# A change to a kernel

A Trainium2 kernel in Tile. Each change is traced through the code before it is run; then its result is given, and at the end why.

## The inputs

From the reference program:

~~~python
D_MODEL = 1024
BATCH = 1
SEQ = 512
DEPTH = 2
GRID_W = 64
CTX_LEN = 256
N_MIXERS = 3
Q_BLOCK = 128
ROPE_THETA = 10000.0
NORM_EPS = 1e-6
N_MOD = 6
MLA_HEADS = 8
MLA_Q_LORA = 512
MLA_KV_LORA = 256
MLA_NOPE = 128
MLA_ROPE = 64
MLA_V = 128
CONV_WIDTH = 3
CONV_DIM = D_MODEL
GQA_HEADS = 16
GQA_KV_HEADS = 8
GQA_HEAD_DIM = 128
MOE_GROUPS = 4
MOE_EXPERTS_PER_GROUP = 8
MOE_EXPERTS = MOE_GROUPS * MOE_EXPERTS_PER_GROUP
MOE_TOP_K = 2
MOE_FF = 512
MOE_BLOCK = 128
kernel_name = "hybrid_mla_conv_gqa_hier_moe_dit"
~~~

The reference program's inputs, by name, type and shape:

~~~text
x: float32 [1, 512, 1024]
c: float32 [1, 1024]
ctx: float32 [1, 256, 1024]
c_ctx: float32 [1024]
w_mod: float32 [2, 1024, 6144]
b_mod: float32 [2, 6144]
norm_mix_g: float32 [2, 1024]
norm_ffn_g: float32 [2, 1024]
mla_w_dq: float32 [1, 1024, 512]
mla_g_q: float32 [1, 512]
mla_w_uq: float32 [1, 512, 1536]
mla_w_dkv: float32 [1, 1024, 320]
mla_g_kv: float32 [1, 256]
mla_w_ukv: float32 [1, 256, 2048]
mla_w_o: float32 [1, 1024, 1024]
conv_w_in: float32 [1, 1024, 3072]
conv_w: float32 [1, 3, 1024]
conv_w_out: float32 [1, 1024, 1024]
gqa_w_qkv: float32 [0, 1024, 4096]
gqa_q_norm_g: float32 [0, 128]
gqa_k_norm_g: float32 [0, 128]
gqa_w_o: float32 [0, 2048, 1024]
moe_w_group: float32 [2, 1024, 4]
moe_b_group: float32 [2, 4]
moe_w_expert: float32 [2, 1024, 32]
moe_b_expert: float32 [2, 32]
moe_w_gate: float32 [2, 32, 1024, 512]
moe_w_up: float32 [2, 32, 1024, 512]
moe_w_down: float32 [2, 32, 512, 1024]
final_norm_g: float32 [1024]
~~~

## The kernel

This version passes the check below. Parts that the changes do not touch are left out, as marked.

~~~python
from contextlib import ExitStack
import numpy as np
import concourse.bass as bass
import concourse.tile as tile
from concourse import mybir
from concourse._compat import with_exitstack
F32 = mybir.dt.float32
F32R = mybir.dt.float32r
BF16 = mybir.dt.bfloat16
I32 = mybir.dt.int32
AF = mybir.ActivationFunctionType
ALU = mybir.AluOpType
AX = mybir.AxisListType.X
PSUM = bass.MemoryType.PSUM
P = 128
D = 1024
SEQ = 512
CTX = 256
NKEY = CTX + SEQ
# ... lines 20 to 26 left out
EXPERTS = 32
# ... lines 28 to 34 left out
NTAB = 5
C_ID = 0
C_IOTA = C_ID + P
C_PIDX = C_IOTA + SEQ
# ... lines 39 to 46 left out
C_SINQ = C_COSQ + SEQ
C_PERM = C_SINQ + SEQ
C_ALL = C_PERM + P
def _constants():
    pos = np.arange(SEQ)
# ... lines 52 to 57 left out
    k[:, C_IOTA:C_IOTA + SEQ] = np.arange(SEQ)
# ... lines 59 to 67 left out
    for r in range(P):
        a, lo, i = (r % ROPE) // 32, (r % 32) < half, r % half
        k[r, C_COSQ:C_COSQ + SEQ] = cos[a, :, i]
        k[r, C_SINQ:C_SINQ + SEQ] = -sin[a, :, i] if lo else sin[a, :, i]
# ... lines 72 to 74 left out
def backbone(ctx: ExitStack, tc: tile.TileContext, A, out):
    nc = tc.nc
    sync, act, dve, pool, pe = nc.sync, nc.scalar, nc.vector, nc.gpsimd, nc.tensor
    keep = ctx.enter_context(tc.tile_pool(name="keep", bufs=1))
    xq = ctx.enter_context(tc.tile_pool(name="xq", bufs=2))
    oz = ctx.enter_context(tc.tile_pool(name="oz", bufs=4))
    ws = ctx.enter_context(tc.tile_pool(name="ws", bufs=6))
# ... lines 82 to 87 left out
    def split(hi, lo, src, lo_engine=dve):
        act.copy(hi, src)
        lo_engine.tensor_sub(lo, src, hi.bitcast(F32))
    def mm3(o, ah, al, bh, bl, first, last):
        pe.matmul(o, ah, bh, start=first, stop=False)
        pe.matmul(o, ah, bl, start=False, stop=False)
        pe.matmul(o, al, bh, start=False, stop=last)
    st_kv = ExitStack()
    kv = st_kv.enter_context(tc.tile_pool(name="kv", bufs=1))
    st_c = ExitStack()
    cp_ = st_c.enter_context(tc.tile_pool(name="start", bufs=1))
# ... lines 99 to 104 left out
        act.activation(cond[:, :, r], craw[:, r, :], AF.Silu)
    lat = keep.tile([P, 8], F32, name="lat")
    dve.tensor_copy(lat, cond[:, :, 0])
    bcol, gcol = {}, {}
    def load_columns(l, pool_, eng):
        bcol[l] = pool_.tile([P, 6, 8], F32, name=f"bcol{l}{pool_.name}")
        gcol[l] = pool_.tile([P, 2, 8], F32, name=f"gcol{l}{pool_.name}")
        eng.dma_start(bcol[l], A["b_mod"][l].rearrange("(v p j) -> p v j", v=6, p=P))
        eng.dma_start(gcol[l][:, 0], A["norm_mix_g"][l].rearrange("(p j) -> p j", p=P))
        eng.dma_start(gcol[l][:, 1], A["norm_ffn_g"][l].rearrange("(p j) -> p j", p=P))
    def load_x(name, after_first=lambda: None):
        b = [xblk(f"{name}{i}") for i in range(2)]
        xs = [b[t // 2][:, t % 2 * D:(t % 2 + 1) * D] for t in range(4)]
        for t in range(4):
            sync.dma_start(xs[t], A["x"][0, t * P:(t + 1) * P])
            if t == 0:
                after_first()
        return xs
    kc = keep.tile([P, C_KEEP], F32, name="kc")
    x0 = load_x("xa", lambda: sync.dma_start(kc, A["consts"][:, :C_KEEP]))
    ident = kc[:, C_ID:C_ID + P]
    iota = kc[:, C_IOTA:C_IOTA + SEQ]
    i8 = kc[:, C_I8:C_I8 + PER]
    ones = keep.tile([P, P], F32, name="ones")
    dve.memset(ones, 1.0)
    nrm = keep.tile([P, 32], F32, name="nrm")
    cw = keep.tile([P, 3, 8], F32, name="cw")
    ones_b = keep.tile([P, P], BF16, name="ones_b")
# ... lines 133 to 140 stand in the diff
        sync.dma_start(wt, A["w_mod"][l].rearrange("(p j) f -> p j f", j=8)[:, j, g * TILE:(g + 1) * TILE])
        return wt.rearrange("k (v p h q) -> k v h p q", v=2, p=P, h=2)
    def mod_product(mps, mv, j, first, last):
        for i in range(4):
            pe.matmul(mps[32 * i:32 * i + 32, :], cond[:, j, :], mv[:, i // 2, i % 2],
                      start=first, stop=last, tile_position=(0, 32 * i))
    def mod_finish(psum, macc, l, g):
        nr = 2 if (l, g) == (0, 0) else 1
        tps = psum.tile([P, 4, P], F32, tag="s1", name=f"mtp{l}{g}")
        for q in range(4):
            pe.transpose(tps[:, q, :], macc[:, :, q], ident)
        tv = tps.rearrange("p q (v h s) -> p v h q s", v=2, h=2)
        for r in range(nr):
            dve.tensor_add(
                mcol[:, l, 2 * g:2 * g + 2, r, :].rearrange("p v (h q) -> p v h q", h=2),
                tv[:, :, :, :, r],
                bcol[l][:, 2 * g:2 * g + 2, :].rearrange("p v (h q) -> p v h q", h=2))
        for v in range(2):
            mod_gain(l, 2 * g + v, nr)
    def mod_gain(l, v, nr):
        if v in (1, 4):
            for r in range(nr):
                c = mcol[:, l, v, r, :]
                dve.scalar_tensor_tensor(c, c, 1.0, gcol[l][:, 0 if v == 1 else 1, :], op0=ALU.add, op1=ALU.mult)
    def mod_steps(psum, wacc, l, v, h, blk, by_pool):
# ... lines 166 to 170 left out
        def step(j):
            w, c = mv[j // 4][:, j % 4], lat[:, j:j + 1]
            if j == 0:
                act.activation(wacc, w, AF.Identity, scale=c)
            elif by_pool:
# ... lines 176 to 179 left out
                pool.tensor_add(wacc, wacc, w)
            else:
                dve.scalar_tensor_tensor(wacc, w, c, wacc, op0=ALU.mult, op1=ALU.add)
        def finish():
            ps = psum.tile([P, 8], F32, tag="s1", name=f"mps{l}{v}{h}")
            wv = wacc.rearrange("k (p j) -> k p j", j=8)
            hs = slice(64 * h, 64 * h + 64)
            for j in range(8):
                pe.matmul(ps[hs, j:j + 1], wv[:, :, j], ones[:, :1], start=True, stop=True, tile_position=(0, 64 * h))
            dve.tensor_add(mcol[hs, l, v, 0, :], ps[hs], bcol[l][hs, v, :])
# ... lines 190 to 192 left out
    def diag_rows(diag, col, engine=dve):
        engine.tensor_mul(diag.rearrange("k (p j) -> k p j", j=8),
                       ident.unsqueeze(2).to_broadcast([P, P, 8]),
                       col.unsqueeze(1).to_broadcast([P, P, 8]))
    def rstd_of(sp, ss, n, dim, name, within=None):
        if within is None:
            v, s, r, t = (sp.tile([P, n], F32, tag=f"r{k}{n}", bufs=4 if k == "r" else 2, name=name + k) for k in "vsrt")
# ... lines 200 to 203 left out
        dve.reciprocal(r, s)
        dve.tensor_mul(t, r, r)
        dve.tensor_mul(t, t, v)
        dve.tensor_scalar(t, t, -0.5, 1.5, op0=ALU.mult, op1=ALU.add)
        dve.tensor_mul(r, r, t)
        return r
    def sq_sum(dst, src, width, junk):
        act.activation(junk[:, :width], src, AF.Square, accum_out=dst)
    def norms(srcs, junk):
        r = []
        def start():
            act.activation(nrm[:, 31:], ones[:, :1], AF.Sqrt)
        def root(i):
            v = rstd_of(None, nrm[:, 10 * i:10 * i + 2], 2, D, "", nrm[:, 10 * i + 2:])
            r.extend(v[:, k:k + 1] for k in range(2))
        def step(i):
            at = 10 * (i // 2) + i % 2
            sq_sum(nrm[:, at:at + 1], srcs[i], D, junk(i))
            if i == 2:
                root(0)
        return r, start, step, lambda: root(1)
    def keep_clock(psum, tag, n, name, after=None):
        ps = psum.tile([P, 512], F32, tag=tag, name=f"idle{name}")
        if after is not None:
            pe.matmul(ps[:, :P], ones, after, start=True, stop=True)
        for i in range(n):
            pe.matmul(ps, ones_b, ones_b.unsqueeze(1).to_broadcast([P, 4, P]), start=True, stop=True)
    def transposed(tp, src):
        v = src.rearrange("t (p j) -> t j p", j=8)
        for j in range(8):
            pe.transpose(tp[j // 4][:, j % 4, :], v[:, j, :], ident)
    STEPS = SEQ // SLOTS + 1
    gates = {(l, e, i): None for l in range(DEPTH) for e in range(EXPERTS) for i in range(4)}
    downs = {}
    def load_gates(l, n, big):
        e, h, w = n // 4, n % 4 // 2, ("moe_w_gate", "moe_w_up")[n % 2]
        if e < EXPERTS:
            b = (ozblk if n % 11 in (2, 3) else big)(f"gu{l}_{n}", F32).rearrange("p (j f) -> p j f", j=4)
            sync.dma_start(b, A[w][l, e].rearrange("(p j) f -> p j f", j=8)[:, 4 * h:4 * h + 4, :])
            gates[l, e, n % 4] = b
    def load_down(l, e):
        if e < EXPERTS:
            downs[l, e] = []
            for h in range(2):
                b = wblk(f"d{l}_{e}_{h}").rearrange("p (q f) -> p q f", q=2)
                sync.dma_start(b, A["moe_w_down"][l, e][256 * h:256 * h + 256].rearrange("(q p) f -> p q f", q=2))
                downs[l, e].append(b)
    def wo_half(w, nm, dh, rawblk, blk):
        wv = w.rearrange("(k p) f -> p k f", p=P)
        raws, hi, lo, steps = [], [], [], []
        def load():
            for kh in range(2):
                raw = rawblk(f"wo{nm}{dh}{kh}")
                sync.dma_start(raw.rearrange("p (k f) -> p k f", k=4),
                               wv[:, 4 * kh:4 * kh + 4, dh * 512:(dh + 1) * 512])
                raws.append(raw)
        def make(kh, k):
            if k == 0:
                hi.append(blk(f"woh{nm}{dh}{kh}", F32R))
                lo.append(blk(f"wol{nm}{dh}{kh}", F32R))
            s = slice(k * 512, (k + 1) * 512)
            split(hi[kh][:, s], lo[kh][:, s], raws[kh][:, s], pool if k % 2 else dve)
        for kh in range(2):
            for k in range(4):
                steps.append(lambda kh=kh, k=k: make(kh, k))
        return load, steps, hi, lo
    def out_projection(psum, sp, l, hi, lo, halves, x, big, within, per_tile):
# ... lines 271 to 274 left out
        for dh in range(2):
            wh, wl = halves[dh]
            for t in range(4):
                ps = psum.tile([P, 512], F32, tag="s1", name=f"op{l}{dh}{t}")
                for k in range(8):
                    s = slice(k % 4 * 512, (k % 4 + 1) * 512)
                    mm3(ps, hi(k)[:, t * P:(t + 1) * P], lo(k)[:, t * P:(t + 1) * P],
                        wh[k // 4][:, s], wl[k // 4][:, s], k == 0, k == 7)
                    within(dh, t, k)
                if n == 0:
                    for h in range(2):
                        gps = psum.tile([P, 512], F32, tag="s1", name=f"g1ps{l}{h}")
                        pe.matmul(gps, ones, diag[:, h * 512:(h + 1) * 512], start=True, stop=True)
                        act.copy(g1[:, h * 512:(h + 1) * 512], gps)
                    diag_rows(diag, mcol[:, l, 5, 0, :], pool)
                if n == 3:
                    gps = psum.tile([P, 512], F32, tag="s1", name=f"g2ps{l}")
                    for h in range(2):
                        pe.matmul(gps[64 * h:64 * h + 64, :], ones[:, :64], diag[:, h * 512:(h + 1) * 512],
                                  start=True, stop=True, tile_position=(0, 64 * h))
                    act.copy(diag[:, :512], gps)
                n += 1
                dve.tensor_mul(ps, ps, g1[:, dh * 512:(dh + 1) * 512])
                xs = x[t][:, dh * 512:(dh + 1) * 512]
                dve.tensor_add(xs, xs, ps)
                per_tile(dh, t)
        return diag[:, :512]
    def router_parts(psum, sp, l, x, big):
        NL = GROUPS + EXPERTS
        wr = sp.tile([P, 8, NL], F32, tag="wr", name=f"wr{l}")
        sync.dma_start(wr[:, :, :GROUPS], A["moe_w_group"][l].rearrange("(p j) f -> p j f", j=8))
        sync.dma_start(wr[:, :, GROUPS:], A["moe_w_expert"][l].rearrange("(p j) f -> p j f", j=8))
        bias = sp.tile([P, NL], F32, tag="bge", name=f"bge{l}")
        sync.dma_start(bias[:, :GROUPS], A["moe_b_group"][l].partition_broadcast(P))
        sync.dma_start(bias[:, GROUPS:], A["moe_b_expert"][l].partition_broadcast(P))
        lg = sp.tile([P, 4, NL], F32, tag="lg", name=f"lg{l}")
        shr = sp.tile([P, NL], F32, tag="shr", name=f"shr{l}")
        rs_ = sp.tile([P, 4, 8], F32, tag="rs", name=f"rs{l}")
        hold = {}
        tb = big(f"rtmp{l}")
        dve.memset(tb[:, :1], 0.0)
        fparts = [big(f"fp{l}{i}", BF16).rearrange("p (w f) -> p w f", w=4) for i in range(3)]
        def part(t, w):
            return (fparts[t][:, w] if t < 3 else fparts[w][:, 3]).rearrange("k (j p) -> k j p", j=8)
        def weights():
            ps = psum.tile([P, NL], F32, tag="s1", name=f"shp{l}")
            for j in range(8):
                pe.matmul(ps[:NL, 0:1], wr[:, j, :], mcol[:, l, 3, 0, j:j + 1], start=j == 0, stop=j == 7)
            dg = sp.tile([P, NL], F32, tag="shd", name=f"shd{l}")
            act.copy(dg[:NL, 0:1], ps[:NL, 0:1])
            dve.tensor_scalar_mul(dg[:NL], ident[:NL, :NL], dg[:NL, 0:1])
            for j in range(8):
                dve.tensor_scalar_mul(wr[:, j, :], wr[:, j, :], mcol[:, l, 4, 0, j:j + 1])
            hold["dg"] = dg
        def shifts():
            dg = hold["dg"]
            ps = psum.tile([P, NL], F32, tag="s1", name=f"shb{l}")
            pe.matmul(ps, ones[:NL, :], dg[:NL], start=True, stop=True)
            act.copy(shr, ps)
        def square(t):
            if t == 0:
                hold["xn"] = big(f"xn{l}").rearrange("p (b f) -> p b f", b=2)
                hold["fT"] = tb[:, D:].rearrange("p (j t) -> p j t", j=8)
            sq_sum(rs_[:, t, 0:1], x[t], D, hold["xn"][:, t % 2])
        def root(t):
            hold["r", t] = rstd_of(None, rs_[:, t, 0:1], 1, D, "", rs_[:, t, 1:])
        def scaled(t):
            dve.tensor_scalar_mul(hold["xn"][:, t % 2], x[t], hold["r", t])
        def parts_of(t, w):
            v = hold["xn"][:, t % 2].rearrange("k (p j) -> k j p", j=8)
            act.copy(part(t, w), v)
            if w < 2:
                (dve if w and t < 2 else pool).tensor_sub(v, v, part(t, w))
        def turn(t):
            hold[t] = [psum.tile([P, 4, P], F32, tag="s1", name=f"ftp{l}{t}{h}") for h in range(2)]
            transposed(hold[t], x[t])
        def turned(t):
            tp, fT = hold[t], hold["fT"]
            act.copy(fT[:, :4], tp[0])
            dve.tensor_copy(fT[:, 4:], tp[1])
        def logits(t):
            fT = hold["fT"]
            ps = psum.tile([P, P], F32, tag="s1", name=f"lgp{l}{t}")
            for j in range(8):
                pe.matmul(ps[:NL], wr[:, j, :], fT[:, j, :], start=j == 0, stop=j == 7)
            lT = hold["lT", t] = sp.tile([P, P], F32, tag="lT", bufs=2, name=f"lT{l}{t}")
            act.copy(lT[:NL], ps[:NL])
        def logits_turn(t):
            lT = hold["lT", t]
            pt = hold["pt", t] = psum.tile([P, NL], F32, tag="s1", name=f"lgt{l}{t}")
# ... lines 365 to 369 left out
        def route():
# ... lines 371 to 380 left out
            def wide(v, w):
                return v.unsqueeze(2).to_broadcast([P, v.shape[1], w])
# ... lines 383 to 394 left out
            ie = i8.unsqueeze(1).to_broadcast([P, 4 * GROUPS, PER])
            ig = i8[:, :GROUPS].unsqueeze(1).to_broadcast([P, 4, GROUPS])
# ... lines 397 to 401 left out
            keep_clock(psum, "s1", 18, f"a{l}")
            cmp = new(EXPERTS, STEPS)[:1]
            th, tw = new(STEPS)[:1], new(STEPS)[:1]
            dve.tensor_scalar(th, iota[:1, :STEPS], SLOTS / 2, SLOTS / 2, op0=ALU.mult, op1=ALU.add)
            dve.tensor_scalar(tw, iota[:1, :STEPS], float(SLOTS), -float(SLOTS), op0=ALU.mult, op1=ALU.add)
# ... lines 407 to 420 left out
            bt = bias.unsqueeze(1).to_broadcast([P, 4, NL])
# ... lines 422 to 431 left out
            keep_clock(psum, "s1", 12, f"q{l}", q.rearrange("p a b -> p (a b)"))
# ... lines 433 to 443 left out
            asg = sp.tile([P, 4, EXPERTS], BF16, tag="asg", name=f"asg{l}")
            ghe = gh.unsqueeze(3).to_broadcast([P, 4, GROUPS, PER])
            dve.tensor_mul(asg.rearrange("p t (g e) -> p t g e", g=GROUPS), deep(q), ghe)
            pp = psum.tile([P, 4, EXPERTS], F32, tag="s1", name=f"pp{l}")
            for t in range(4):
                for u in range(t + 1):
                    pe.matmul(pp[:, t, :], tri_b if u == t else ones_b, asg[:, u, :], start=u == 0, stop=u == t)
            cp = psum.tile([1, EXPERTS], F32, tag="s1", name=f"cp{l}")
            for u in range(4):
                pe.matmul(cp, ones_b[:, :1], asg[:, u, :], start=u == 0, stop=u == 3)
            keep_clock(psum, "s1", 10, f"b{l}")
# ... lines 455 to 459 left out
            p1 = new(4, EXPERTS)
            dve.scalar_tensor_tensor(p1, pp, 1.0, asg, op0=ALU.add, op1=ALU.mult)
            dve.tensor_scalar_add(posm, p1, -1.0)
            cs = new(EXPERTS)[:1]
            act.copy(cs, cp)
            def rest():
                dve.tensor_tensor(cmp, cs.unsqueeze(2).to_broadcast([1, EXPERTS, STEPS]),
                                  th.unsqueeze(1).to_broadcast([1, EXPERTS, STEPS]), op=ALU.is_gt)
# ... lines 468 to 479 left out
                for n in range(3):
                    dve.tensor_copy(R[:, :, :, 2 + n], left)
                    if n < 2:
                        dve.tensor_sub(left, left, R[:, :, :, 2 + n])
                act.activation(cs, cs, AF.Silu)
            return rest
        return square, root, scaled, parts_of, turn, turned, logits, logits_turn, logits_out, route, part, weights, shifts, exp_tables
    def moe(l, x, big, part, weights, gain, start, step, ahead=lambda i: None):
        with ExitStack() as st:
            psum = st.enter_context(tc.tile_pool(name=f"mps{l}", bufs=1, space=PSUM))
            mp = st.enter_context(tc.tile_pool(name=f"mp{l}", bufs=1))
# ... lines 491 to 498 left out
            tab = mp.tile([P, EXPERTS + 2, 2], F32, name=f"tab{l}")
            tabh = mp.tile([P, EXPERTS, 2], F32, name=f"tabh{l}")
            sel = mp.tile([P, 2], F32, name=f"sel{l}")
            NB = 2
            def onehot(pos, first, nb, tag):
                pt = mp.tile([P, 4, nb, SLOTS], BF16, tag=f"pt{nb}", bufs=nb, name=f"pt{l}_{tag}")
                dve.tensor_tensor(pt, pos.unsqueeze(3).to_broadcast([P, 4, nb, SLOTS]),
                                  iota[:, first:first + SLOTS].unsqueeze(1).unsqueeze(1).to_broadcast([P, 4, nb, SLOTS]),
                                  op=ALU.is_equal)
                return pt
            def table(pt, r, nb, c0, tag, n=SLOTS):
                tb = psum.tile([P, nb, NTAB], F32, tag="xt", name=f"tb{l}_{tag}")
# ... lines 511 to 519 left out
            def fetch(pt, dst, js, tag, evac=True, bank="xt", lists=range(NB)):
                ns = slice(lists[0] * SLOTS, (lists[-1] + 1) * SLOTS)
                xt = psum.tile([P, len(js), ns.stop - ns.start], F32, tag=bank, name=f"xt{l}_{tag}_{js[0]}")
                for t in range(4):
                    for w in range(3):
                        for j in js:
                            pe.matmul(xt[:, j - js[0], :], part(t, w)[:, j, :], pt[:, t].rearrange("p i s -> p (i s)")[:, ns],
                                      start=j == js[0] and t == 0 and w == 0, stop=j == js[-1] and t == 3 and w == 2)
                def out_():
# ... lines 529 to 531 left out
                if not evac:
                    return out_
                out_()
# ... lines 535 to 546 left out
            def h_T(n, tag, sl=sl, hT=hT):
                c = FF * n // P
                tp = psum.tile([P, 256], F32, tag="ht", name=f"htp{l}_{tag}")[:, :c]
                for q in range(c // P):
                    pe.transpose(tp[:, q * P:(q + 1) * P], sl[:, q * P:(q + 1) * P], ident)
                act.copy(hT[:, :c], tp)
# ... lines 553 to 563 left out
            def weighted(y, tw, onehots=True, lo_engine=pool):
# ... lines 565 to 568 left out
                if onehots:
                    dve.tensor_scalar(ohs, iota, tw[:, 0:1], None, op0=ALU.is_equal)
                lo_engine.tensor_sub(y0[64:], ys[:64], y0[:64].bitcast(F32))
                lo_engine.tensor_sub(y1[:64], ys[64:], y1[64:].bitcast(F32))
            def combine(ns, tag):
                for n in ns:
                    t, h = n // 2, n % 2
                    cps = psum.tile([P, 512], F32, tag="c", bufs=3, name=f"c{l}_{tag}_{n}")
# ... lines 577 to 579 left out
            def block(e, pos, first, tag):
                pt = onehot(pos, first, 1, tag)
                xr = psum.tile([P, 512], F32, tag="xt", name=f"xr{l}_{tag}")
                for t in range(4):
                    for w in range(3):
                        for h in range(2):
                            pe.matmul(xr[64 * h:64 * h + 64, :], pt[:, t, 0, :], part(t, w)[:, 4 * h:4 * h + 4, :],
                                      start=t == 0 and w == 0, stop=t == 3 and w == 2, tile_position=(0, 64 * h))
                act.copy(ys, xr)
                table(pt, R[:, :, e:e + 1, :], 1, EXPERTS, tag)
# ... lines 590 to 598 left out
                for q in range(2):
                    c = slice(q * P, (q + 1) * P)
                    gu = psum.tile([P, 2, P], F32, tag="o" if q == 0 else "c", bufs=1 if q == 0 else 3, name=f"gu{l}_{tag}{q}")
# ... lines 602 to 611 left out
                dve.tensor_scalar(ohs, iota, tab[:, EXPERTS, 0:1], None, op0=ALU.is_equal)
                for q in range(2):
                    c = slice(q * P, (q + 1) * P)
                    tp = psum.tile([P, P], F32, tag="xt", name=f"htp{l}_{tag}{q}")
                    pe.transpose(tp, slo[:, c], ident)
                    act.copy(hTo[:, c], tp)
# ... lines 618 to 624 left out
                for c in cs:
                    dve.scalar_tensor_tensor(ys[:, c], y[:, c], tab[:, EXPERTS, 1:2], g2[:, c], op0=ALU.mult, op1=ALU.mult)
# ... lines 627 to 631 left out
                for q, c in enumerate(cs):
                    for t in range(4):
                        cps = psum.tile([P, 2, 256], F32, tag="c", bufs=3, name=f"c{l}_{tag}_{t}{q}")
# ... lines 635 to 638 left out
            def further(e, nv):
                with tc.If(nv > 4):
                    po = mp.tile([P, 4, 1], F32, tag="po", name=f"po{l}_{e}")
                    dve.tensor_scalar_add(po, posm[:, :, e:e + 1], -float(2 * SLOTS))
# ... lines 643 to 646 left out
            def tables(b):
                es = slice(b * NB, (b + 1) * NB)
                pts[b] = onehot(posm[:, :, es], 0, NB, f"b{b}")
                def rest(n=0):
                    table(pts[b], R[:, :, es, :], NB, b * NB, f"b{b}n{n}")
# ... lines 652 to 662 left out
            def ahead_of(e, tag):
# ... lines 664 to 670 left out
                if b == EXPERTS // NB:
# ... lines 672 to 691 left out
            def expert_more(e, y, blocks):
# ... lines 693 to 698 left out
                def start_block(k):
                    pto[k] = onehot(posm[:, :, e:e + 1], blocks[k][0], 1, f"o{tag}{k}")
                def fetch_block(k):
                    n = blocks[k][1]
                    for h, bank in enumerate(("o", "ht")):
                        xt = psum.tile([P, 4, n], F32, tag=bank, name=f"xo{l}_{tag}{k}{h}")
                        for t in range(4):
                            for w in range(3):
                                for j in range(4):
                                    pe.matmul(xt[:, j], part(t, w)[:, 4 * h + j, :], pto[k][:, t, 0, :n],
# ... lines 709 to 713 left out
                    table(pto[k], R[:, :, e:e + 1, :], 1, EXPERTS + k, f"o{tag}{k}", n)
                def gates_of(k, between, *out_):
# ... lines 716 to 718 left out
                    gate_up(x_, e, n, gu, between, *out_)
                def end_of(k):
                    n = blocks[k][1]
                    dve.tensor_scalar(ohs, iota, tab[:, EXPERTS + k, 0:1], None, op0=ALU.is_equal)
                    def down_():
                        yo = psum.tile([P, 512], F32, tag="xt", name=f"yo{l}_{tag}{k}")
                        down(e, n, yo, hTo)
                        weighted(yo, tab[:, EXPERTS + k], False, dve)
# ... lines 727 to 751 left out
            for e in range(EXPERTS):
# ... lines 753 to 771 left out
                if e % 2 and b + 2 < EXPERTS // NB:
                    tables(b + 2)()
                weighted(y, sel, True, dve if e == EXPERTS - 1 else pool)
                if e == EXPERTS - 1:
# ... lines 776 to 789 left out
                if EXPERTS - 3 <= e < EXPERTS - 1:
                    ahead(e - EXPERTS + 3)
# ... lines 792 to 795 left out
    psum_ = st_ps.enter_context(tc.tile_pool(name="ps0", bufs=1, space=PSUM))
    class _PS:
        def __init__(self, p, n2, n1):
            self.p, self.n = p, {"s2": n2, "s1": n1}
        def tile(self, shape, dt, tag, name):
            return self.p.tile(shape, dt, tag=tag, name=name, bufs=self.n[tag])
    ps0 = _PS(psum_, 1, 6)
    ckT = [kv.tile([P, 2, NKEY], F32R, name=f"ckT{i}") for i in range(2)]
    kA = kv.tile([P, NKEY], F32R, name="kA")
    kB = kv.tile([P, NKEY], F32R, name="kB")
# ... lines 806 to 816 left out
    def split_q(hp):
        a = raws[hp][0]
        uH, uL = wblk(f"uH{hp}", F32R)[:, :8 * QW], wblk(f"uL{hp}", F32R)[:, :8 * QW]
        av = a.rearrange("p (j h c) -> p j h c", j=4, h=2)
        uH, uL = (x.rearrange("p (j g c) -> p j g c", j=4, g=3) for x in (uH, uL))
        for j in range(4):
            split(uH[:, j, 2, :].rearrange("p (h c) -> p h c", h=2), uL[:, j, 2, :].rearrange("p (h c) -> p h c", h=2),
                  av[:, j, :, NOPE:], dve)
            split(uH[:, j, 0:2, :], uL[:, j, 0:2, :], av[:, j, :, :NOPE], pool)
        uq[hp] = (uH, uL)
    def split_kv(hp):
        b = raws[hp][1]
        kvS = wblk(f"kvS{hp}", F32R)
        for j in range(2):
            s = slice(j * 512, (j + 1) * 512)
            split(kvS[:, s], kvS[:, 1024 + j * 512:1024 + (j + 1) * 512], b[:, s], pool if hp else dve)
        ukv[hp] = kvS.rearrange("p (w j h s c) -> p w j h s c", w=2, j=2, h=2, s=2)
    with st_c:
        sp = cp_
# ... lines 836 to 847 left out
        for h in range(2):
            raw = wblk(f"wdkv{h}")[:, :4 * KW].rearrange("p (j f) -> p j f", j=4)
            sync.dma_start(raw, A["mla_w_dkv"][0].rearrange("(p j) f -> p j f", j=8)[:, 4 * h:4 * h + 4, :])
            wdkv.append(raw)
        for h in range(2):
            raw = wblk(f"wdq{h}").rearrange("p (j f) -> p j f", j=4)
            sync.dma_start(raw, A["mla_w_dq"][0].rearrange("(p j) f -> p j f", j=8)[:, 4 * h:4 * h + 4, :])
            wdq.append(raw)
# ... lines 856 to 860 left out
        def eblk(name, dt=F32R):
            return sp.tile([P, TILE], dt, tag="e", bufs=4, name=name)
        xTl = sp.tile([P, 8, SEQ], F32, name="xTl")
        xTc = eblk("xTc", F32).rearrange("p (j t) -> p j t", j=8)
        junk = sp.tile([P, D], F32, name="junk")
        dve.tensor_copy(R[:, :, :, 0], kc[:, C_PIDX:C_PIDX + 1].unsqueeze(1).to_broadcast([P, 4, EXPERTS]))
        dve.tensor_copy(R[:, :, :, 1], kc[:, C_TIDX:C_TIDX + 4].unsqueeze(2).to_broadcast([P, 4, EXPERTS]))
        xsrc = x0 + [cx[:, 0], cx[:, 1]]
        xss, xr, xtp = [], [], []
        def x_square(i):
            xss.append(sp.tile([P, 1], F32, tag="xss", bufs=4, name=f"xss{i}"))
            sq_sum(xss[i], xsrc[i], D, junk)
        def x_root(i):
            xr.append(rstd_of(sp, xss[i], 1, D, f"xr{i}"))
        def x_turn(i):
            v = xsrc[i].rearrange("t (p j) -> t j p", j=8)
            xtp.append([ps0.tile([P, 4, P], F32, tag="s1", name=f"xtp{i}{h}") for h in range(2)])
# ... lines 878 to 896 left out
        mps = ps0.tile([P, 512], F32, tag="s1", name="mps00")
# ... lines 898 to 906 left out
        mod_finish(ps0, macc, 0, 0)
# ... lines 908 to 915 left out
        def split_wk(j):
            split(wkS[j // 3][:, 0, j % 3], wkS[j // 3][:, 1, j % 3], wdkv[j // 4][:, j % 4], pool)
        def split_wq(j):
            if j % 2 == 0:
                wqS.append(eblk(f"wqS{j // 2}").rearrange("p (w j f) -> p w j f", w=2, j=2))
            split(wqS[j // 2][:, 0, j % 2], wqS[j // 2][:, 1, j % 2], wdq[j // 4][:, j % 4], pool)
        ckv = [ps0.tile([P, 512], F32, tag="s1", name=f"ckv{t}")[:, :KW] for t in range(2)]
        def ckv_mm(t, j):
# ... lines 924 to 928 left out
            mm3(ckv[t], a, b, wkS[j // 3][:, 0, j % 3], wkS[j // 3][:, 1, j % 3], j == 0, j == 7)
        kpe = sp.tile([P, 6, 2, ROPE], F32, name="kpe")
        ckn = {}
        def ckv_norm(ts_):
            ss = sp.tile([P, 2], F32, tag="ss2", bufs=2, name=f"ckss{ts_[0]}")
            for i, t in enumerate(ts_):
                ckn[t] = sp.tile([P, KVL], F32, tag="cn", bufs=4, name=f"ckn{t}")
# ... lines 936 to 941 left out
        def k_rope(t, o):
# ... lines 943 to 945 left out
            else:
# ... lines 947 to 950 left out
                tm = sp.tile([P, 4, 2, 16], F32, tag="ktm", bufs=2, name=f"ktm{t}")
# ... lines 952 to 959 left out
        def ckv_T(t):
            tp = ps0.tile([P, 2, 2 * P], F32, tag="s1", name=f"cktp{t}")
            for i in range(2):
                for j in range(2):
                    pe.transpose(tp[:, j, i * P:(i + 1) * P], ckn[t + i][:, j * P:(j + 1) * P], ident)
            ts_ = slice(t * P, (t + 2) * P)
            return ckT[0][:, :, ts_], ckT[1][:, :, ts_], tp
        mod_x(xTc[:, 0, :], 1, 0)
        for j in range(8):
# ... lines 969 to 971 left out
            split(aHc[:, j, :], aLc[:, j, :], xTc[:, j, :])
            for t in range(2):
                ckv_mm(t, j)
        dve.tensor_copy(tri_b, ks[:, C_TRI - C_KEEP:C_TRI - C_KEEP + P])
# ... lines 976 to 978 left out
        lat2 = ps0.tile([P, 2, 512], F32, tag="s2", name="ckvl")
        ckv += [lat2[:, i, :KW] for i in range(2)]
        ckv += [ps0.tile([P, 512], F32, tag="s1", name=f"ckv{t}")[:, :KW] for t in (4, 5)]
        cq = [ps0.tile([P, 512], F32, tag="s1", name=f"cq{m}") for m in range(4)]
        def cq_mm(m, j):
            ms = slice(m * P, (m + 1) * P)
            mm3(cq[m], wqS[j // 2][:, 0, j % 2, ms], wqS[j // 2][:, 1, j % 2, ms],
                aHl[j // 4][:, j % 4, :], aLl[j // 4][:, j % 4, :], j == 0, j == 7)
        sqq = [sp.tile([P, SEQ], F32, tag="sqq", bufs=4, name=f"sqq{m}") for m in range(4)]
# ... lines 988 to 994 left out
        for j in range(8):
# ... lines 996 to 999 left out
            split(aHl[j // 4][:, j % 4, :], aLl[j // 4][:, j % 4, :], xTl[:, j, :])
# ... lines 1001 to 1009 left out
        split(*turned)
# ... lines 1011 to 1016 left out
        for m in range(4):
            for j in range(3 if m < 2 else 0, 8):
                cq_mm(m, j)
            cq_evac(m)
            if m == 1:
                split_q(0)
            elif m == 2:
                split_kv(0)
        for t in (2, 4):
            split(*ckv_T(t))
        kps = ps0.tile([P, D], F32, tag="s2", name="kps")
        for t in range(6):
            pe.transpose(kps[:, t * P:(t + 1) * P], kpe[:, t].rearrange("t c i -> t (c i)"), ident)
        act.copy(kA[:64], kps[:64, :NKEY])
        act.copy(kB[64:], kps[64:, :NKEY])
        dve.tensor_sub(kB[:64], kps[:64, :NKEY], kA[:64].bitcast(F32))
        dve.tensor_sub(kA[64:], kps[64:, :NKEY], kB[64:].bitcast(F32))
        rps = ps0.tile([P, 4], F32, tag="s1", name="rps")
        for t in range(4):
            pe.matmul(rps[:, t:t + 1], sqq[0][:, t * P:(t + 1) * P], ones[:, :1], start=True, stop=True)
        r = rstd_of(sp, rps, 4, QL, "cqr")
        act.activation(nrm[:, 31:], ones[:, :1], AF.Exp)
        for i in range(2):
            dve.tensor_scalar(rq[:, i], r, scale * (1 - 2 * i), 0.0, op0=ALU.mult, op1=ALU.add)
    with tc.tile_pool(name="att", bufs=1) as sp:
# ... lines 1042 to 1048 stand in the diff
        def q_nope(h):
            uH, uL = uq[h // 2]
            ps = ps0.tile([P, SEQ], F32, tag="s1", name=f"q{h}")
            for j in range(4):
                mm3(ps, uH[:, j, h % 2, :], uL[:, j, h % 2, :], cqT[0][:, j, :], cqT[1][:, j, :], j == 0, j == 3)
            qn[h] = sp.tile([P, 2, SEQ], F32R, tag="qn", bufs=2, name=f"qn{h}")
            split(qn[h][:, 0], qn[h][:, 1], ps)
        def q_rope(hp):
            uH, uL = uq[hp]
            ps = ps0.tile([P, SEQ], F32, tag="s1", name=f"qrp{hp}")
            for j in range(4):
                mm3(ps, uH[:, j, 2, :], uL[:, j, 2, :],
# ... lines 1061 to 1076 stand in the diff
            act.copy(q[64:, 0], rt[:64])
            act.copy(q[:64, 1], rt[64:])
            pool.tensor_sub(q[:64, 2], rt[:64], q[:64, 0].bitcast(F32))
            pool.tensor_sub(q[64:, 2], rt[64:], q[64:, 1].bitcast(F32))
            qr[hp] = q
        def values(hp, n):
            kvS = ukv[hp]
            if n == 0:
                for h in range(2):
                    vS[2 * hp + h] = sp.tile([P, 2, 6, P], F32R, tag="v", bufs=3, name=f"v{hp}{h}")
            ps = ps0.tile([P, 2, 2, P], F32, tag="s1", name=f"v{hp}_{n}")
            for i in range(2):
                tt = slice((2 * n + i) * P, (2 * n + i + 1) * P)
                for j in range(2):
                    mm3(ps[:, i], ckT[0][:, j, tt], ckT[1][:, j, tt], kvS[:, 0, j, :, 1, :], kvS[:, 1, j, :, 1, :], j == 0, j == 1)
            ns = slice(2 * n, 2 * n + 2)
            for h in range(2):
                act.copy(vS[2 * hp + h][:, 0, ns], ps[:, :, h])
            for h in range(2):
                v = vS[2 * hp + h]
                dve.tensor_sub(v[:, 1, ns], ps[:, :, h], v[:, 0, ns].bitcast(F32))
        def keys(h):
            kvS = ukv[h // 2]
            kT[h] = sp.tile([P, 2, NKEY], F32R, tag="kT", bufs=2, name=f"kT{h}")
            for lo_, hi_ in ((0, 512), (512, NKEY)):
                kps = ps0.tile([P, 512], F32, tag="s1", name=f"k{h}{lo_}")[:, :hi_ - lo_]
                for j in range(2):
                    mm3(kps, kvS[:, 0, j, h % 2, 0, :], kvS[:, 1, j, h % 2, 0, :],
                        ckT[0][:, j, lo_:hi_], ckT[1][:, j, lo_:hi_], j == 0, j == 1)
                split(kT[h][:, 0, lo_:hi_], kT[h][:, 1, lo_:hi_], kps)
        cols = (slice(0, 512), slice(512, NKEY))
        prob, pT = {}, {}
        def scores(u):
            h, qt = u // 4, u % 4
            qs = slice(qt * P, (qt + 1) * P)
            hs = slice(64 * (h % 2), 64 * (h % 2) + 64)
            kr = kB if h % 2 else kA
            k, q, r = kT[h], qn[h], qr[h // 2]
            s = ps0.tile([P, D], F32, tag="s2", name=f"s{u}")
            ops = ((q[:, 0, qs], lambda c: k[:, 0, c]), (q[:, 0, qs], lambda c: k[:, 1, c]),
                   (q[:, 1, qs], lambda c: k[:, 0, c]), (r[:, h % 2, qs], lambda c: kr[:, c]),
                   (r[hs, 2, qs], lambda c: kr[hs, c]))
            for n, (lt, rt) in enumerate(ops):
                for c in cols:
                    pe.matmul(s[:, c], lt, rt(c), start=n == 0, stop=n == 4)
            return s
        def greatest(u, s):
            m = sp.tile([P, 1], F32, tag="m", bufs=2, name=f"m{u}")
            dve.tensor_reduce(m, s[:, :NKEY], axis=AX, op=ALU.max)
# ... lines 1126 to 1132 stand in the diff
        def normalize(u):
            p, sm = prob[u]
            dve.reciprocal(sm, sm)
            dve.tensor_scalar_mul(p, p, sm)
# ... lines 1137 to 1144 stand in the diff
            for k3 in range(2):
# ... lines 1146 to 1162 stand in the diff
            hold[hp] = q_rope(hp)
        def rope_b(hp):
            q_swap(hp, *hold[hp])
        wo = [None, None]
        for hp in range(4):
            u = 8 * hp
            side[u].append(lambda hp=hp: values(hp, 1))
            side[u + 1].append(lambda h=2 * hp + 1: q_nope(h))
            side[u + 2].append(lambda h=2 * hp + 1: keys(h))
            side[u + 3].append(lambda hp=hp: values(hp, 2))
# ... lines 1173 to 1185 stand in the diff
        for n in range(96):
            u = 1 + n * 30 // 96
            if n % 4 == 0:
                side[u - 1].append(lambda n=n: halves[n // 8][0](n % 8 // 4))
            side[u].append(lambda n=n: halves[n // 8][1](n % 8))
            if n % 8 == 7:
                side[u + 2].insert(0, halves[n // 8][2])
        rope_a(0)
        q_nope(0)
# ... lines 1195 to 1213 stand in the diff
            if u < 32:
                normalize(u)
            for f in side[u]:
                f()
            if u == 28:
                wo[0] = wo_half(A["mla_w_o"][0], 0, 0, wblk, wblk)
                wo[0][0]()
# ... lines 1221 to 1227 stand in the diff
    ps0 = _PS(st_ps.enter_context(tc.tile_pool(name="psb", bufs=1, space=PSUM)), 0, 8)
    sync.dma_start(iota, A["consts"][:, C_IOTA:C_IOTA + SEQ])
    bigp = ctx.enter_context(tc.tile_pool(name="big", bufs=12))
    def big(name, dt=F32):
        return bigp.tile([P, TILE * 4 // mybir.dt.size(dt)], dt, tag="blk", name=name)
    def finish_mixer(psum, sp, l, hi, lo, w, first_half, x):
        load1, steps1, h1, l1 = wo_half(w, l, 1, wblk, big)
        load1()
        (square, root, scaled, parts_of, turn, turned, logits, logits_turn, logits_out, route, part, weights,
         shifts, exp_tables) = router_parts(psum, sp, l, x, big)
        work = list(steps1)
        def within(dh, t, k):
            if dh == 1:
                if t > 1 and k == 1:
                    logits(t - 2)
                if t and k == 4:
                    turn(t - 1)
                    turned(t - 1)
                if t > 1 and k == 6:
                    logits_turn(t - 2)
                if t == 3 and k == 7:
                    parts_of(1, 2)
                    logits(2)
        def per_tile(dh, t):
# ... lines 1252 to 1289 left out
        return part, rest, gain
    x1 = load_x("xb")
    with tc.tile_pool(name="sm0", bufs=1) as sp:
        part, rest, gain = finish_mixer(ps0, sp, 0, lambda k: oT[k // 2][:, 0, k % 2, :], lambda k: oT[k // 2][:, 1, k % 2, :],
# ... lines 1294 to 1303 left out
    def split_in(mm, s, first=dve):
        w = big(f"wis{mm}{s}", F32R).rearrange("p (w j c) -> p w j c", w=2, j=8)
        for h in range(2):
            split(w[:, 0, 4 * h:4 * h + 4], w[:, 1, 4 * h:4 * h + 4], raws[mm // 4, s, h][:, :, mm % 4, :],
# ... lines 1308 to 1315 left out
    moe(0, x1, big, part, rest, gain, start, step, ahead)
    with tc.tile_pool(name="ps1", bufs=1, space=PSUM) as psum_:
        ps1 = _PS(psum_, 0, 8)
        with tc.tile_pool(name="sm1", bufs=1) as sp:
# ... lines 1320 to 1324 left out
            def scaling(i):
                nd[i] = sp.tile([P, P], F32, tag="nd", bufs=4, name=f"nd{i}")
                dve.tensor_scalar_mul(nd[i], ident, ry[i])
            def turn(i):
                v = x1[i].rearrange("t (p j) -> t j p", j=8)
                if i % 2 == 0:
                    tps[i // 2] = [ps1.tile([P, 2, 256], F32, tag="s1", name=f"ytp{i}{k}") for k in range(4)]
                for j in range(8):
                    pe.matmul(tps[i // 2][j // 2][:, j % 2, i % 2 * P:i % 2 * P + P], v[:, j, :], nd[i], start=True, stop=True)
            def turned(q):
                ts = slice(2 * q * P, (2 * q + 2) * P)
                for k in range(4):
# ... lines 1337 to 1342 left out
                    if k % 2:
                        for m in (k - 1, k):
                            js = slice(2 * m % 4, 2 * m % 4 + 2)
                            split(aH[m // 2][:, js, ts], aL[m // 2][:, js, ts], xT1[m // 2][:, js, ts], dve if m % 2 else pool)
# ... lines 1347 to 1359 left out
            wacc = sp.tile([P, 512], F32, name="wacc1")
            def load_half(i):
                halves[i] = mod_steps(ps1, wacc, 1, 2 + i // 2, i % 2, big, False)
# ... lines 1363 to 1365 left out
            for mm in range(8):
# ... lines 1367 to 1373 left out
                for s in (1, 2, 0):
                    cps[s] = ps1.tile([P, SEQ], F32, tag="s1", name=f"bcu{mm}{s}")
                def product(s, j):
                    w = ws_parts[mm, s]
                    mm3(cps[s], w[:, 0, j], w[:, 1, j], aH[j // 4][:, j % 4, :], aL[j // 4][:, j % 4, :], j == 0, j == 7)
# ... lines 1379 to 1400 left out
                z = sp.tile([P, SEQ], F32, tag="z", name=f"z{mm}")
                act.copy(z, cps[1])
                cu = sp.tile([P, SEQ + 2], F32, tag="cu", name=f"cu{mm}")
                dve.memset(cu[:, 0:1], 0.0)
                dve.memset(cu[:, SEQ + 1:], 0.0)
                dve.tensor_mul(cu[:, 1:SEQ + 1], z, cps[2])
                dve.tensor_scalar_mul(z, cu[:, 0:SEQ], cw[:, 0, mm:mm + 1])
                dve.scalar_tensor_tensor(z, cu[:, 1:SEQ + 1], cw[:, 1, mm:mm + 1], z, op0=ALU.mult, op1=ALU.add)
                dve.scalar_tensor_tensor(z, cu[:, 2:SEQ + 2], cw[:, 2, mm:mm + 1], z, op0=ALU.mult, op1=ALU.add)
                dve.tensor_mul(z, z, cps[0])
                split(zT[mm // 2][:, 0, mm % 2, :], zT[mm // 2][:, 1, mm % 2, :], z)
                halves[mm][2]()
        with tc.tile_pool(name="sm1b", bufs=1) as sp:
            part, rest, gain = finish_mixer(ps1, sp, 1, lambda k: zT[k // 2][:, 0, k % 2, :], lambda k: zT[k // 2][:, 1, k % 2, :],
# ... lines 1415 to 1426 left out
    moe(1, x1, big, part, rest, gain, begin, step_out)
# ... lines 1428 to 1438 left out
_OUTS = [((1, SEQ, D), "float32")]
def kernel(**inputs):
# ... lines 1441 to 1451 left out
    outs = [nc.dram_tensor(f"out_{i}_dram", s, mybir.dt.from_np(np.dtype(d)), kind="ExternalOutput").ap()
# ... lines 1453 to 1458 left out
~~~

## The check

Each version is built for the chip and then run in the instruction-level simulator with its race detector on. The run must end, and the outputs must be finite and agree with the reference within bounds. A version can fail by a data race, a semaphore race, a deadlock, NaN or inf, wrong values, a read of memory that it has not written, or a refusal by the build. The simulator fills memory that was never written with NaN and refuses most reads of bytes that still belong to an earlier tile. Tile gives a tile its slot at its first write; tiles of one tag take their slots in the order in which the code first writes them, while other ready work may be reordered; a deadlock over slots is found when the kernel is built.

## Change 1, to the kernel above

~~~diff
--- before.py
+++ after.py
@@ -133,8 +133,9 @@
     dve.memset(ones_b, 1.0)
     tri_b = keep.tile([P, P], BF16, name="tri_b")
     mcol = keep.tile([P, DEPTH, 6, 2, 8], F32, name="mcol")
-    R = keep.tile([P, 4, EXPERTS, NTAB], BF16, name="R")
-    posm = keep.tile([P, 4, EXPERTS], F32, name="posm")
+    shared = keep.tile([P, 512], F32, name="shared")
+    R = shared[:, :320].bitcast(BF16).rearrange("p (t e n) -> p t e n", t=4, e=EXPERTS)
+    posm = shared[:, 320:320 + 4 * EXPERTS].rearrange("p (t e) -> p t e", t=4)
     novi = keep.tile([1, EXPERTS], I32, name="novi")
     def mod_load(l, g, j, blk):
         wt = blk(f"wm{l}{g}{j}", F32)
@@ -1042,7 +1043,6 @@
         cosq = kq[:, C_COSQ - C_START:C_COSQ - C_START + SEQ]
         sinq = kq[:, C_SINQ - C_START:C_SINQ - C_START + SEQ]
         permr = sp.tile([P, P], F32R, name="permr")
-        wacc = sp.tile([P, 512], F32, name="wacc")
         dve.tensor_copy(permr, kq[:, C_PERM - C_START:C_PERM - C_START + P])
         oT = [None] * 4
         qn, qr, kT, vS = {}, {}, {}, {}
@@ -1061,16 +1061,16 @@
                     cqT[0][:, j, :], cqT[1][:, j, :], j == 0, j == 3)
             rr = sp.tile([P, 2, SEQ], F32R, tag="rr", name=f"rr{hp}")
             split(rr[:, 0], rr[:, 1], ps)
-            rot = sp.tile([P, 2, SEQ], F32, tag="rot", name=f"rot{hp}")
-            dve.tensor_mul(rot[:, 0], ps, cosq)
+            rot = sp.tile([P, SEQ], F32, tag="rot", name=f"rot{hp}")
+            dve.tensor_mul(rot, ps, cosq)
             return rr, rot
         def q_swap(hp, rr, rot):
             sw = ps0.tile([P, SEQ], F32, tag="s1", name=f"sw{hp}")
             pe.matmul(sw, permr, rr[:, 0], start=True, stop=False)
             pe.matmul(sw, permr, rr[:, 1], start=False, stop=True)
-            dve.tensor_mul(rot[:, 1], sw, sinq)
-            rt = rot[:, 0]
-            dve.tensor_add(rt, rt, rot[:, 1])
+            dve.tensor_mul(sw, sw, sinq)
+            rt = rot
+            dve.tensor_add(rt, rt, sw)
             q = sp.tile([P, 3, SEQ], F32R, tag="qr", bufs=2, name=f"qr{hp}")
             act.copy(q[:64, 0], rt[:64])
             act.copy(q[64:, 1], rt[64:])
@@ -1126,7 +1126,7 @@
             dve.tensor_mul(m, m, rq[:, 1, u % 4:u % 4 + 1])
             return m
         def soft(u, s, m):
-            p = sp.tile([P, NKEY], F32, tag="p", bufs=3, name=f"p{u}")
+            p = sp.tile([P, NKEY], F32, tag="p", bufs=2, name=f"p{u}")
             sm = sp.tile([P, 1], F32, tag="sm", bufs=2, name=f"sm{u}")
             act.activation(p, s[:, :NKEY], AF.Exp, bias=m, scale=rq[:, 0, u % 4:u % 4 + 1], accum_out=sm)
             prob[u] = (p, sm)
@@ -1137,8 +1137,7 @@
             prob[u] = p
         def prob_T(u):
             if u % 2 == 0:
-                pT[u // 2] = sp.tile([P, 2, 6, 256], F32R, tag="pT", name=f"pT{u // 2}")
-            t = pT[u // 2]
+                pT[u // 2] = [sp.tile([P, 2, 3, 256], F32R, tag="pT", bufs=3, name=f"pT{u // 2}{i}") for i in range(2)]
             p = prob[u]
             qq = slice(u % 2 * P, (u % 2 + 1) * P)
             out_ = []
@@ -1146,17 +1145,24 @@
                 tp = ps0.tile([P, 3, P], F32, tag="s1", name=f"ptp{u}{k3}")
                 for k in range(3):
                     pe.transpose(tp[:, k, :], p[:, (3 * k3 + k) * P:(3 * k3 + k + 1) * P], ident)
-                out_.append((t[:, 0, 3 * k3:3 * k3 + 3, qq], t[:, 1, 3 * k3:3 * k3 + 3, qq], tp))
+                t = pT[u // 2][k3]
+                out_.append((t[:, 0, :, qq], t[:, 1, :, qq], tp))
             return out_
-        def attend(f):
+        avs = {}
+        def attend(f, part):
             h = f // 2
+            if part == 0:
+                avs[f] = ps0.tile([P, 256], F32, tag="s1", name=f"av{f}")
+            av = avs[f]
+            for k in range(3 * part, 3 * part + 3):
+                t = pT[f][part]
+                mm3(av, vS[h][:, 0, k, :], vS[h][:, 1, k, :], t[:, 0, k % 3, :], t[:, 1, k % 3, :], k == 0, k == 5)
+            if part == 0:
+                return []
             if h % 2 == 0 and f % 2 == 0:
                 oT[h // 2] = ozblk(f"oT{h // 2}").rearrange("p (w h t) -> p w h t", w=2, h=2)
-            av = ps0.tile([P, 256], F32, tag="s1", name=f"av{f}")
-            for k in range(6):
-                mm3(av, vS[h][:, 0, k, :], vS[h][:, 1, k, :], pT[f][:, 0, k, :], pT[f][:, 1, k, :], k == 0, k == 5)
             hf = slice(f % 2 * 256, (f % 2 + 1) * 256)
-            return oT[h // 2][:, 0, h % 2, hf], oT[h // 2][:, 1, h % 2, hf], av
+            return [(oT[h // 2][:, 0, h % 2, hf], oT[h // 2][:, 1, h % 2, hf], av)]
         side = {u: [] for u in range(34)}
         hold = {}
         def rope_a(hp):
@@ -1173,13 +1179,13 @@
             if hp < 3:
                 side[u + 2].insert(0, lambda hp=hp: load_pair(hp + 1))
                 side[u + 3].append(lambda hp=hp: split_q(hp + 1))
+                side[u + 4].append(lambda hp=hp: split_kv(hp + 1))
                 side[u + 4].append(lambda hp=hp: rope_a(hp + 1))
                 side[u + 5].append(lambda hp=hp: rope_b(hp + 1))
-                side[u + 5].append(lambda hp=hp: split_kv(hp + 1))
                 side[u + 5].append(lambda hp=hp: q_nope(2 * hp + 2))
                 side[u + 6].append(lambda hp=hp: keys(2 * hp + 2))
                 side[u + 7].append(lambda hp=hp: values(hp + 1, 0))
-        waccs = (wacc, iota)
+        waccs = (shared, iota)
         halves = [mod_steps(ps0, waccs[i % 2], *lv, i % 2, wblk, True)
                   for i, lv in enumerate((l, v) for l, v in [(0, v) for v in range(2, 6)] + [(1, v) for v in range(2)]
                                          for _ in range(2))]
@@ -1195,19 +1201,16 @@
         rope_b(0)
         keys(0)
         values(0, 0)
-        for u in range(32 + 2):
+        for u in range(32 + 1):
             todo_ = []
             if u < 32:
                 s = scores(u)
-            if u >= 4 and u % 2 == 0:
-                todo_.append(attend(u // 2 - 2))
-            if u > 1:
-                todo_ += prob_T(u - 2)
+            if u:
+                todo_ += prob_T(u - 1)
+            if u > 2:
+                todo_ = attend((u - 3) // 2, (u - 3) % 2) + todo_
             if u < 32:
                 m = greatest(u, s)
-            if todo_ and u % 2:
-                split(*todo_.pop(0))
-            if u < 32:
                 soft(u, s, m)
             for f in todo_:
                 split(*f)
@@ -1221,7 +1224,8 @@
             if u >= 30:
                 for f in wo[0][1][(u - 30) * 3:(u - 29) * 3]:
                     f()
-        split(*attend(15))
+        attend(15, 0)
+        split(*attend(15, 1)[0])
     st_kv.close()
     st_ps.close()
     st_ps = ExitStack()
~~~

### Trace

1. The hunks in order.
   - Setup: `R` (bf16, 640 per partition) and `posm` (128 fp32) become views of one tile `shared` `[P, 512]` in `keep`.
   - Attention setup: the separate `wacc` goes.
   - Rope: `rot` halves to `[P, SEQ]`, and the sine product is made in place in the PSUM tile `sw`.
   - `soft`: tag `p` goes from three buffers to two.
   - `prob_T`/`attend`: `pT` becomes two half tiles per f with `bufs=3`, and `attend` gets a part, with `av` open across two trips.
   - Side list: `split_kv` moves to u + 4, ahead of `rope_a`. `waccs = (shared, iota)`.
   - Main loop: 33 trips instead of 34, `prob_T` one trip after its scores, and a two-part tail.

2. Shapes of the views. 320 fp32 bitcast to bf16 give 640, and 4 · 32 · 5 = 640. `posm` takes columns 320 to 447, which is 4 · 32. Columns 448 to 511 belong to neither. The two views do not overlap, so the layout closes.

3. Space. `keep` loses 1280 + 512 B and gains 2048 B, a growth of 256 B. `att` loses 2048 B (`wacc`), 2048 B (`rot`) and 3072 B (`p`). `pT` goes from 12288 B to 3 · 6144 = 18432 B, a gain of 6144 B. The net change in `att` is −1024 B, so no space is missing there, the growth of `keep` included.

4. Operands of the rope. `dve.tensor_mul(sw, sw, sinq)` has one PSUM input and an fp32 PSUM output. `dve.tensor_add(rt, rt, sw)` again has one PSUM input. The Trainium skill's PSUM page allows at most one PSUM tensor input to a VectorE instruction and wants 4-byte writes there. Both conditions hold.

5. Do the `pT` slots turn over?
   - u = 1 writes the first query half of pT[0][0] and pT[0][1]; u = 2 writes the second half.
   - u = 3 calls `attend(0, 0)` before the splits of `prob_T(2)`. pT[1][0] takes the third slot, and pT[1][1] takes the slot of pT[0][0], whose reader is already issued.
   - u = 4 runs `attend(0, 1)` and frees pT[0][1]. u = 5 gives that slot to pT[2][0], while `attend(1, 0)` frees pT[1][0] for pT[2][1].
   - The last trip, u = 32, runs `attend(14, 1)` and `prob_T(31)`; the tail runs both parts of f = 15.
   
   Every release is issued ahead of the write that needs it.

6. `p` with two buffers: p{u − 1} is transposed in trip u, before `soft(u)`; p{u + 1} needs the slot of p{u − 1}, already read. This closes.

7. `av` across trips. It holds one of six `s1` slots from part 0 to part 1. The `tp` tiles and the side work between do not read `av` and have the other five `s1` slots, so nothing that its release waits on needs its slot. The accumulation starts at k == 0 and stops at k == 5 in its own PSUM tile, and two live tiles never share a bank. No second group clears its bits.

8. The shorter loop. The latest printed side entry is at n = 95: u = 1 + 2850 // 96 = 30, with the finish in `side[32]`. Trip 32 exists. The eight `wo` steps run as 0:3, 3:6 and 6:9 in trips 30 to 32. Nothing printed is lost.
   
   `values(1, 0)` at u = 7 wants the slot of v0 for v3. The last reader of v0 is `attend(1, 1)` at u = 6. That also closes.

9. `split_kv` earlier. `keys(2hp + 1)` at u + 2 and `values(hp, 2)` at u + 3 are the last readers of the old `kvS`, and both come before u + 4. The raw block is released earlier than before. No circle is visible.

10. Who owns the bytes of `shared` over time? In the start phase `dve.tensor_copy(R[:, :, :, 0], kc[:, C_PIDX...])` and `dve.tensor_copy(R[:, :, :, 1], kc[:, C_TIDX...])` put the token's partition index and tile index in entries 0 and 1. This happens once, before attention.
    
    In attention, the even `halves` then run `act.activation(wacc, w, AF.Identity, scale=c)` and `pool.tensor_add(wacc, wacc, w)` over all 512 columns of `shared`. `R` is overwritten six times over.

11. Are entries 0 and 1 restored before the expert tables read them? The router's `rest` prints `dve.tensor_copy(R[:, :, :, 2 + n], left)` for n = 0 to 2, so only entries 2, 3 and 4. `posm` is fully rewritten by `tensor_scalar_add(posm, p1, -1.0)`.
    
    `iota`, the other borrowed buffer, has its reload: `sync.dma_start(iota, A["consts"]...)`. The printed lines have no such line for `R`, and the diff adds none. Lines 468 to 479 and 511 to 519 are not shown, but the only printed writer of those two entries is in the start phase. The dependencies on the tile order these accesses, so this is no race and no unwritten read: the bytes are old `wacc` data.

12. What do those bytes look like as bf16? Entry n of slot k = t · 32 + e sits at bf16 index 5k + n. An even index is the low half of an fp32 word, taken as little-endian, and its bits are the tail of a mantissa from a sum of eight products.
    
    For each expert one of entries 0 and 1 is a low half in all four token tiles, giving 4 · 128 = 512 such values. About 1 in 256 has all exponent bits set, which is NaN or inf, so roughly two per expert are expected and about 64 over the whole of `R`.

13. How far does it go? `table(pts[b], R[:, :, es, :], ...)` multiplies the one-hots by `R` on TensorE. A zero in the one-hot times NaN or inf is NaN, so a bad token spoils the index sum of every slot of that expert.
    
    The later `dve.tensor_scalar(ohs, iota, tw[:, 0:1], None, op0=ALU.is_equal)` may turn a NaN index into a zero one-hot. Then rows would only go missing, and the output would be finite but wrong. The non-finite value in `tab` itself comes first.

14. Weighing. The slot, bank and space changes close. The fault that is met on every schedule is `shared` used as `wacc` after the index entries were written to `R`. It should show as NaN or inf in the expert tables of layer 0. If the simulator lets these through until the output, wrong values are the second choice.

Verdict before the run: it produces NaN or inf (chance of passing: 3 in 100).

### Result

The version produced NaN or inf.

~~~text
NonfiniteError: shared_100 has 1 nan elements, 0.15625%
~~~

## Trying a fix

Step 11 found the fault. `shared_100` is the tile under `R`; 1 NaN at 0.15625% means 640 elements, 128 partitions by `NTAB` = 5, one expert's likely table operand. Entries 0 and 1 must be written after the last `wacc` use; `kc` still holds their sources.

~~~diff
--- before.py
+++ after.py
@@ -865,6 +865,4 @@
         xTc = eblk("xTc", F32).rearrange("p (j t) -> p j t", j=8)
         junk = sp.tile([P, D], F32, name="junk")
-        dve.tensor_copy(R[:, :, :, 0], kc[:, C_PIDX:C_PIDX + 1].unsqueeze(1).to_broadcast([P, 4, EXPERTS]))
-        dve.tensor_copy(R[:, :, :, 1], kc[:, C_TIDX:C_TIDX + 4].unsqueeze(2).to_broadcast([P, 4, EXPERTS]))
         xsrc = x0 + [cx[:, 0], cx[:, 1]]
         xss, xr, xtp = [], [], []
@@ -1231,4 +1229,6 @@
     st_ps = ExitStack()
     ps0 = _PS(st_ps.enter_context(tc.tile_pool(name="psb", bufs=1, space=PSUM)), 0, 8)
+    dve.tensor_copy(R[:, :, :, 0], kc[:, C_PIDX:C_PIDX + 1].unsqueeze(1).to_broadcast([P, 4, EXPERTS]))
+    dve.tensor_copy(R[:, :, :, 1], kc[:, C_TIDX:C_TIDX + 4].unsqueeze(2).to_broadcast([P, 4, EXPERTS]))
     sync.dma_start(iota, A["consts"][:, C_IOTA:C_IOTA + SEQ])
     bigp = ctx.enter_context(tc.tile_pool(name="big", bufs=12))
~~~

The copies now follow all six uses of `shared` as `wacc`, and the router fills entries 2 to 4, so all five are indices or gates before any table. `C_PIDX` lies past the borrowed `iota` columns. No tile or space is added. Layer 1 accumulates in `wacc1`, so the entries last. What remains is a value fault in the reordered attention that the NaN stopped from showing; the recounted order gives no sign of one. Chance of passing: 90 in 100.

The patched version passed the check.

The pass confirms that the two copies were the missing restore and that the sources in `kc` still served after attention. The patched version was not run on a chip. The patch is a cure: the whole loan of `shared` stays. It gives up only making these copies in the start phase; now they wait for the last `wacc` use. `iota` and `posm` need no mending. The reordered attention passed as part of the whole; no run tested a hunk of it alone.

## Why change 1 failed

The rule that decides comes from the code: data written once needs its bytes until its last read. Before the change `R` had its own tile in `keep` and attention accumulated in a separate `wacc`, so one write in the start phase was enough for both layers. With one tile for both, the order that Tile keeps between the accesses protects the bytes from a race, but not from being replaced. A chip would be harmed too: by the code, the token indices are lost even where the bits are finite.

The trace in hindsight. The forecast was right, by the right cause. Steps 10 to 12 decided it: the one-time write, the borrowing, the missing restore and the bf16 bit count.

Step 13 is false in "The non-finite value in `tab` itself comes first": the message names `shared_100`, the bytes under `R`, and not `tab` or another table result. Step 14's "in the expert tables of layer 0" falls with it.

The result settles step 14's doubt whether the simulator lets the values through. Whether lines 468 to 479 or 511 to 519 hold a restore was an open gap in step 11; the failure and the pass with restored entries speak against one. The patched version leaves the slot, bank, space and side-list changes of steps 3 to 9 in place and passes, so those steps' conclusion that they close held in this run.

To carry over. When a change lends a tile's bytes as scratch, list every part that is written before the loan and read after it, and find the line that rewrites each such part before that read, as `iota` has its reload and entries 0 and 1 of `R` did not.
